# A change to a kernel

A Trainium2 kernel in Tile for eight cores. Each change is traced through the code before it is run; then its result is given, and at the end why.

## The inputs

From the reference program:

~~~python
D_MODEL = 1024
BATCH = 1
SEQ = 256
DEPTH = 1
DEC_BATCH = 1
DEC_SEQ = 512
PAST_LEN = 128
GRID_W = 64
D_MIX = D_MODEL
D_ATTN = D_MIX // 2
D_CONV = D_MIX - D_ATTN
HEAD_DIM = 64
N_HEADS = D_ATTN // HEAD_DIM
NA_ROWS_MAX = 8
NA_COLS = 16
CONV_WIDTH = 31
N_GROUPS = 4
EXPERTS_PER_GROUP = 8
N_EXPERTS = N_GROUPS * EXPERTS_PER_GROUP
TOP_K = 2
D_EXPERT = D_MODEL // 2
MOE_BLOCK = 128
EPS = 1e-6
D_IN = 3 * D_ATTN + 2 * D_CONV
kernel_name = 'hymba_natten_conformer_hmoe_encoder'
_drawn_inputs = setup_float32
def setup_float32(seed: int = 0) -> dict:
    key = jax.random.key(0)
    ks = jax.random.split(key, 24)
    f32 = jnp.float32
    nrm = lambda k, s, sc: jax.random.normal(k, s, f32) * sc
    return {
        'x_prompt': nrm(ks[0], (BATCH, SEQ, D_MODEL), 1.0),
        'x_sample': nrm(ks[1], (DEC_BATCH, DEC_SEQ, D_MODEL), 1.0),
        'norm1_g': 1.0 + nrm(ks[2], (DEPTH, D_MODEL), 0.02),
        'w_in': nrm(ks[3], (DEPTH, D_MODEL, D_IN), D_MODEL ** -0.5),
        'rpb': nrm(ks[4], (DEPTH, N_HEADS, 2 * NA_ROWS_MAX - 1, 2 * NA_COLS - 1), 0.1),
        'attn_out_g': 1.0 + nrm(ks[5], (DEPTH, D_ATTN), 0.02),
        'conv_w': nrm(ks[6], (DEPTH, CONV_WIDTH, D_CONV), CONV_WIDTH ** -0.5),
        'conv_b': nrm(ks[7], (DEPTH, D_CONV), 0.02),
        'conv_ln_g': 1.0 + nrm(ks[8], (DEPTH, D_CONV), 0.02),
        'conv_ln_b': nrm(ks[9], (DEPTH, D_CONV), 0.02),
        'conv_out_g': 1.0 + nrm(ks[10], (DEPTH, D_CONV), 0.02),
        'w_out': nrm(ks[11], (DEPTH, D_MIX, D_MODEL), D_MIX ** -0.5),
        'norm2_g': 1.0 + nrm(ks[12], (DEPTH, D_MODEL), 0.02),
        'w_group': nrm(ks[13], (DEPTH, D_MODEL, N_GROUPS), D_MODEL ** -0.5),
        'b_group': nrm(ks[14], (DEPTH, N_GROUPS), 0.01),
        'w_expert': nrm(ks[15], (DEPTH, N_GROUPS, D_MODEL, EXPERTS_PER_GROUP), D_MODEL ** -0.5),
        'b_expert': nrm(ks[16], (DEPTH, N_GROUPS, EXPERTS_PER_GROUP), 0.01),
        'w_e_gate': nrm(ks[17], (DEPTH, N_EXPERTS, D_MODEL, D_EXPERT), D_MODEL ** -0.5),
        'w_e_up': nrm(ks[18], (DEPTH, N_EXPERTS, D_MODEL, D_EXPERT), D_MODEL ** -0.5),
        'w_e_down': nrm(ks[19], (DEPTH, N_EXPERTS, D_EXPERT, D_MODEL), D_EXPERT ** -0.5),
        'final_g': 1.0 + nrm(ks[20], (D_MODEL,), 0.02),
    }
def setup_float32(seed=0):
    import zlib
    import numpy as np
    out = dict(_drawn_inputs(seed))
    spreads = {}
    factors = {'conv_ln_g': 2.76,
     'conv_out_g': 2.671,
     'b_group': 15.766,
     'b_expert': 15.764,
     'final_g': 8.711,
     'attn_out_g': 4.898,
     'conv_ln_b': 5.516,
     'norm2_g': 3.916}
    for name, (base, spread) in spreads.items():
        noise = np.random.default_rng([zlib.crc32(name.encode()), seed]).standard_normal(out[name].shape)
        drawn = base * np.exp(spread * noise) if base else spread * noise
        out[name] = __import__('jax').numpy.asarray(drawn.astype(out[name].dtype))
    for name, factor in factors.items():
        out[name] = (out[name] * factor).astype(out[name].dtype)
    return out
def setup_inputs():
    return {k: jnp.asarray(v).astype(jnp.bfloat16) for k, v in setup_float32(0).items()}
~~~

## The kernel

This version passes the check below.

~~~python
from contextlib import ExitStack
import numpy as np
import concourse.bass as bass
import concourse.tile as tile
from concourse import mybir
F32 = mybir.dt.float32
F16 = mybir.dt.float16
BF = mybir.dt.bfloat16
I32 = mybir.dt.int32
U32 = mybir.dt.uint32
ALU = mybir.AluOpType
AF = mybir.ActivationFunctionType
AX = mybir.AxisListType
GROUPS = [list(range(8))]
EPS = 1e-6
NEG = -60000.0
CAP = 128
BIG = 1024.0
def input_shard_spec():
    c8 = ("core_a", "core_b", "hbm")
    return {
        "rpb": (None, c8, None, None),
        "conv_w": (None, None, c8),
        "conv_b": (None, c8),
    }
def _consts():
    i = np.arange(128)
    eye = np.eye(128)
    ps = np.zeros((128, 128))
    ps[127 - ((i // 8) % 8 * 16 + i // 64 * 8 + i % 8), i] = 1.0
    pp = np.zeros((128, 128))
    pp[127 - ((i // 8) % 4 * 32 + i // 32 * 8 + i % 8), i] = 1.0
    masks = []
    for t in (0, 1, 3):
        col = 16 * t + 15 - (i % 16)
        cs = np.clip(col - 8, 0, 48)[:, None]
        key = (16 * t - 8 + np.arange(32))[None, :]
        masks.append(np.where((key >= cs) & (key < cs + 16), 0.0, NEG))
    for t in range(2):
        col = 32 * t + 31 - (i % 32)
        cs = np.clip(col - 8, 0, 48)[:, None]
        key = (32 * t - 8 + np.arange(48))[None, :]
        masks.append(np.where((key >= cs) & (key < cs + 16), 0.0, NEG))
    iota = np.broadcast_to(i[None, :], (128, 128))
    tok = ((i // 16) * 96 + i % 16)[:, None] + 16 * np.arange(6)[None, :]
    parts = [
        ("ident", eye), ("idst", np.tile(np.eye(64), (2, 1))), ("perm_s", ps), ("perm_p", pp),
        ("ms0", masks[0]), ("ms1", masks[1]), ("ms2", masks[2]), ("mp0", masks[3]), ("mp1", masks[4]),
        ("iota", iota), ("tri", (i[:, None] < i[None, :]).astype(float)), ("ones", np.ones((128, 128))),
        ("tok", tok - BIG),
    ]
    off, o = {}, 0
    for n, a in parts:
        off[n] = (o, a.shape[1])
        o += a.shape[1]
    return np.concatenate([a for _, a in parts], axis=1).astype(np.float16), off
def kernel(tc, ins, outs):
    nc = tc.nc
    V, S, T, G, Y = nc.vector, nc.scalar, nc.tensor, nc.gpsimd, nc.sync
    x_s, x_p = ins["x_sample"][0], ins["x_prompt"][0]
    out_p, out_s = outs[0][0], outs[1][0]
    cnp, coff = _consts()
    ctx = ExitStack()
    ctx.enter_context(nc.allow_non_contiguous_dma(reason="small parameter vectors"))
    kp = ctx.enter_context(tc.sbuf_pool(name="keep", bufs=1))
    wk = ctx.enter_context(tc.sbuf_pool(name="work", bufs=1))
    dp = ctx.enter_context(tc.tile_pool(name="dram", bufs=1, space=bass.MemoryType.DRAM))
    pst = ExitStack()
    p1 = pst.enter_context(tc.sbuf_pool(name="p1", bufs=1))
    pid_s = S.partition_id()
    pid_y = Y.partition_id()
    cst_d = nc.inline_tensor(cnp, name="cst16")
    cst = kp.tile([128, cnp.shape[1]], F16, name="cst")
    def C(n):
        return cst[:, coff[n][0]:coff[n][0] + coff[n][1]]
    ident, iota, ones16 = C("ident"), C("iota"), C("ones")
    xt = [p1.tile([128, 1024], BF, name=f"x{i}") for i in range(6)]
    xsv = x_s.rearrange("(r a c) f -> a r (c f)", r=8, a=8)
    xpv = x_p.rearrange("(r a c) f -> a r (c f)", r=4, a=8)
    wraw = p1.tile([128, 8, 5, 64], BF, name="wraw")
    wv = ins["w_in"][0].rearrange("(k p) (s c) -> p k s c", p=128, s=5)
    def load_x(i):
        if i < 4:
            for a in range(2):
                Y.dma_start(out=xt[i][64 * a:64 * a + 64], in_=xsv[2 * i + a].rearrange("r (c f) -> r c f", c=8))
        else:
            for a in range(4):
                Y.dma_start(out=xt[i][32 * a:32 * a + 32], in_=xpv[4 * (i - 4) + a].rearrange("r (c f) -> r c f", c=8))
    rp = p1.tile([1, 544], BF, name="rp")
    V.memset(rp[:], 0.0)
    S.dma_start(out=rp[:, 16:481], in_=ins["rpb"][0].rearrange("h a b -> h (a b)"))
    pk = p1.tile([48, 128], BF, name="pk")
    V.memset(pk[:], 0.0)
    cwv = ins["conv_w"][0]
    load_x(0)
    S.dma_start(out=cst[:], in_=cst_d[:, :])
    G.dma_start(out=pk[0:8, :], in_=ins["norm1_g"][0].rearrange("(k p) -> k p", p=128))
    load_x(1)
    S.dma_start(out=wraw[:, :, 0, :], in_=wv[:, :, 0, bass.ds(pid_s * 64, 64)])
    S.dma_start(out=wraw[:, :, 1, :], in_=wv[:, :, 1, bass.ds(pid_s * 64, 64)])
    scr = dp.tile([1, 544], BF, name="scr")
    G.dma_start(out=scr[:], in_=rp[:])
    load_x(2)
    for s in (3, 4):
        S.dma_start(out=wraw[:, :, s, :], in_=wv[:, :, s, bass.ds(pid_s * 64, 64)])
    load_x(3)
    S.dma_start(out=wraw[:, :, 2, :], in_=wv[:, :, 2, bass.ds(pid_s * 64, 64)])
    G.dma_start(out=pk[8:24, 0:64], in_=cwv[0:31:2, :])
    G.dma_start(out=pk[8:23, 64:128], in_=cwv[1:31:2, :])
    G.dma_start(out=pk[24:28, :], in_=ins["conv_out_g"][0].rearrange("(k p) -> k p", p=128))
    G.dma_start(out=pk[28:32, :], in_=ins["attn_out_g"][0].rearrange("(k p) -> k p", p=128))
    load_x(4)
    load_x(5)
    bs = p1.tile([128, 8, 32], BF, name="bs")
    bp = p1.tile([128, 4, 48], BF, name="bp")
    sa = scr[:]
    for r in range(8):
        (S if r % 2 else G).dma_start(out=bs[16 * r:16 * r + 16],
                    in_=bass.AP(sa.tensor, sa.offset + 16 - 8 + 31 * r, [[1, 16], [31, 8], [1, 32]]))
    for r in range(4):
        (S if r % 2 else G).dma_start(out=bp[32 * r:32 * r + 32],
                    in_=bass.AP(sa.tensor, sa.offset + 16 + 4 * 31 - 24 + 31 * r, [[1, 32], [31, 4], [1, 48]]))
    cb = wk.tile([128, 64], BF, name="cb")
    G.dma_start(out=cb[:], in_=ins["conv_b"][:, :].to_broadcast([128, 64]))
    g2k = wk.tile([128, 8], BF, name="g2k")
    wrb = wk.tile([128, 8, 36], BF, name="wrb")
    xo = wk.tile([96, 1024], BF, name="xo")
    lng = wk.tile([96, 512], BF, name="lng")
    lnb = wk.tile([96, 512], BF, name="lnb")
    fg = wk.tile([96, 1024], BF, name="fg")
    g2r = wk.tile([96, 1024], BF, name="g2r")
    rb = wk.tile([96, 36], BF, name="rb")
    G.dma_start(out=lng[:], in_=ins["conv_ln_g"][:, :].to_broadcast([96, 512]))
    G.dma_start(out=lnb[:], in_=ins["conv_ln_b"][:, :].to_broadcast([96, 512]))
    G.dma_start(out=g2k[:], in_=ins["norm2_g"][0].rearrange("(p k) -> p k", k=8))
    G.dma_start(out=wrb[:, :, 0:4], in_=ins["w_group"][0].rearrange("(p k) g -> p k g", k=8))
    for g in range(4):
        G.dma_start(out=wrb[:, :, 4 + 8 * g:12 + 8 * g], in_=ins["w_expert"][0][g].rearrange("(p k) e -> p k e", k=8))
    G.dma_start(out=rb[:, 0:4], in_=ins["b_group"][:, :].to_broadcast([96, 4]))
    G.dma_start(out=rb[:, 4:36], in_=ins["b_expert"][:, :, :].rearrange("l g e -> l (g e)").to_broadcast([96, 32]))
    G.dma_start(out=g2r[:], in_=ins["norm2_g"][:, :].to_broadcast([96, 1024]))
    G.dma_start(out=fg[:], in_=ins["final_g"][:].unsqueeze(0).to_broadcast([96, 1024]))
    Y.dma_start(out=xo[0:64], in_=x_s.rearrange("(t s) f -> t s f", t=4)[:, bass.ds(pid_y * 16, 16), :])
    Y.dma_start(out=xo[64:96], in_=x_p.rearrange("(t s) f -> t s f", t=2)[:, bass.ds(pid_y * 16, 16), :])
    hist = []
    def wload(out, in_):
        d = Y.dma_start(out=out, in_=in_)
        if len(hist) >= 3:
            tc.add_manual_dep(d.ins, hist[-3].ins.name,
                              mybir.DependencyInfo(mybir.DependencyClass.Sync, mybir.DependencyReason.DATA), reason="pace")
        hist.append(d)
    wo_r = wk.tile([128, 8, 1024], BF, name="wo_r")
    wov = ins["w_out"][0].rearrange("(k p) f -> p k f", p=128)
    for h in range(4):
        k0 = (4 + 2 * h) % 8
        wload(wo_r[:, k0:k0 + 2, :], wov[:, k0:k0 + 2, :])
    wg, wu, wd = [], [], []
    for g in range(4):
        e = bass.ds(pid_y + 8 * g, 1)
        for lst, key, kk in ((wg, "w_e_gate", 8), (wu, "w_e_up", 8), (wd, "w_e_down", 4)):
            a = kp.tile([128, kk, 4096 // kk], BF, name=f"{key}{g}")
            src = ins[key][0][e].rearrange("e (k p) f -> p (e k) f", p=128)
            for h in range(2):
                wload(a[:, kk // 2 * h:kk // 2 * (h + 1), :], src[:, kk // 2 * h:kk // 2 * (h + 1), :])
            lst.append(a)
    mhalf = kp.tile([128, 1], F32, name="mhalf")
    G.memset(mhalf[:], -0.5)
    onesb = kp.tile([128, 1], F16, name="onesb")
    G.memset(onesb[:], 1.0)
    zz = p1.tile([128, 832], F16, name="zz")
    G.memset(zz[:], 0.0)
    ident32 = kp.tile([128, 128], F32, name="ident32")
    identb = kp.tile([128, 128], BF, name="identb")
    zero = wk.tile([128, 1024], BF, name="zero")
    G.memset(zero[:], 0.0)
    accD = dp.tile([768, 1024], BF, name="accD")
    HD = dp.tile([768, 1024], BF, name="HD")
    junkw = kp.tile([128, 1], F32, name="junkw")
    def rpow(dst, src, mul, pool, tag, n=96):
        t = pool.tile([n, 1], F32, name=f"rp{tag}", bufs=2)
        V.tensor_scalar(t[:], src, mul, EPS, ALU.mult, ALU.add)
        G.tensor_tensor(dst, t[:], mhalf[0:n], ALU.pow)
    hT = p1.tile([128, 8, 768], F16, name="hT")
    wf = wraw[:].bitcast(F16)
    send_a = wk.tile([64, 8, 96], F16, name="send_a")
    send_c = wk.tile([128, 6, 64], F16, name="send_c")
    with tc.psum_pool(name="ps1", bufs=1) as ps:
        pkp = ps.tile([128, 48], BF, name="tp", bufs=2)
        V.tensor_copy(identb[:], ident)
        T.transpose(pkp[:], pk[:], identb[0:48, 0:48])
        pkt = kp.tile([128, 48], F32, name="pkt")
        V.tensor_copy(pkt[:], pkp[:])
        for s in (0, 1, 3, 4, 2):
            for k in range(8):
                (G if k % 2 else V).tensor_scalar(wf[:, k, s], wraw[:, k, s], pkt[:, k:k + 1], None, ALU.mult)
        for i in range(6):
            ss = p1.tile([128, 1], F32, name="ss", bufs=2)
            junk = p1.tile([128, 1024], BF, name="junk", bufs=1)
            S.activation(junk[:], xt[i][:], AF.Square, accum_out=ss[:])
            rs = p1.tile([128, 1], F32, name="rs", bufs=2)
            rpow(rs[:], ss[:], 1.0 / 1024, p1, "x", 128)
            xn = p1.tile([128, 1024], F16, name="xn", bufs=2)
            V.tensor_scalar(xn[:], xt[i][:], rs[:], None, ALU.mult)
            tp = ps.tile([128, 8, 128], F16, name="tp", bufs=2)
            for k in range(8):
                T.transpose(tp[:, k, :], xn[:, 128 * k:128 * k + 128], ident)
            V.tensor_copy(hT[:, :, 128 * i:128 * i + 128], tp[:])
        cwh = p1.tile([128, 16], F16, name="cwh")
        G.tensor_scalar(cwh[:], pkt[:, 8:24], 0.5, None, ALU.mult)
        dg = p1.tile([128, 16, 64], F16, name="dg")
        G.tensor_tensor(dg[:], C("idst").unsqueeze(1).to_broadcast([128, 16, 64]),
                        cwh[:].unsqueeze(2).to_broadcast([128, 16, 64]), ALU.mult)
        bm_s, bm_p = [], []
        for n in range(3):
            t = p1.tile([128, 8, 32], F16, name=f"bms{n}")
            G.tensor_tensor(t[:], bs[:], C(f"ms{n}").unsqueeze(1).to_broadcast([128, 8, 32]), ALU.add)
            bm_s.append(t)
        for n in range(2):
            t = p1.tile([128, 4, 48], F16, name=f"bmp{n}")
            G.tensor_tensor(t[:], bp[:], C(f"mp{n}").unsqueeze(1).to_broadcast([128, 4, 48]), ALU.add)
            bm_p.append(t)
        qT = p1.tile([64, 768], F16, name="qT")
        kT = p1.tile([64, 768], F16, name="kT")
        zzs = zz[:, 0:542]
        zzp = zz[:, 544:832]
        for j in range(3):
            o, n = 256 * j, 256
            pq = ps.tile([128, 512], F32, name="mm", bufs=4)
            for k in range(8):
                T.matmul(pq[:, 0:n], wf[:, k, 0:2, :], hT[:, k, o:o + n], start=(k == 0), stop=(k == 7))
            V.tensor_scalar(qT[:, o:o + n], pq[0:64, 0:n], 0.125, None, ALU.mult)
            S.copy(kT[:, o:o + n], pq[64:128, 0:n])
            pz = ps.tile([128, 512], F32, name="mm", bufs=4)
            na = 4 if j < 2 else 8
            nr = 8 if j < 2 else 4
            for k in range(8):
                T.matmul(pz[:, 0:n], wf[:, k, 3:5, :], hT[:, k, o:o + n].rearrange("p (a r c) -> p r a c", a=na, c=8),
                         start=(k == 0), stop=(k == 7))
            th = p1.tile([64, 256], F32, name="th", bufs=2)
            S.activation(th[:], pz[64:128, 0:n], AF.Tanh, scale=0.5)
            w = 8 * na
            for half, d in ((0, 15), (64, 14)):
                zo = d + (32 * j if j < 2 else 544)
                dst = zz[half:half + 64, zo:zo + 64 * (nr - 1) + w]
                dst = bass.AP(dst.tensor, dst.offset, [list(dst.ap[0]), [64, nr], [1, w]])
                V.scalar_tensor_tensor(dst, th[:].rearrange("p (r c) -> p r c", r=nr), 1.0,
                                       pz[0:64, 0:n].rearrange("p (r c) -> p r c", r=nr), ALU.add, ALU.mult)
        pc = ps.tile([128, 6, 64], F32, name="mm", bufs=4)
        for t in range(6):
            o = 128 * t if t < 4 else 544 + 128 * (t - 4)
            for i in range(16):
                T.matmul(pc[:, t, :], zz[:, o + 2 * i:o + 2 * i + 128], dg[:, i, :], start=(i == 0), stop=(i == 15))
        V.tensor_tensor(send_c[:], pc[:], cb[:].unsqueeze(1).to_broadcast([128, 6, 64]), ALU.add)
        pv = ps.tile([128, 8, 64], F32, name="mm", bufs=4)
        vt = p1.tile([128, 8, 64], F16, name="vt")
        blocks = {}
        spec = [("s", 8, 24), ("s", 24, 40), ("s", 40, 56), ("s", 0, 8), ("s", 56, 64), ("p", 24, 40), ("p", 0, 24), ("p", 40, 64)]
        for b, (w, c0, c1) in enumerate(spec):
            nr = 8 if w == "s" else 4
            m = nr * (c1 - c0)
            o = (0 if w == "s" else 512) + nr * c0
            blocks[(w, c0, c1)] = (b, m)
            for k in range(8):
                T.matmul(pv[0:m, b, :], hT[:, k, o:o + m], wf[:, k, 2, :], start=(k == 0), stop=(k == 7))
        S.copy(vt[:, 0:3, :], pv[:, 0:3, :])
        S.copy(vt[0:64, 3:6, :], pv[0:64, 3:6, :])
        S.copy(vt[0:96, 6:8, :], pv[0:96, 6:8, :])
        sav = send_a[:].rearrange("p (r i) (t q) -> p t r i q", r=2, t=6)
        jobs = []
        for i in range(4):
            bl = [[("s", 0, 8), ("s", 8, 24)], [("s", 8, 24), ("s", 24, 40)], [("s", 24, 40), ("s", 40, 56)], [("s", 40, 56), ("s", 56, 64)]][i]
            jobs.append(("s", i, qT[:, 128 * i:128 * i + 128], kT[:, 0:512], 8, 16 * i - 8, bm_s[(0, 1, 1, 2)[i]], bl))
        for i in range(2):
            bl = [[("p", 0, 24), ("p", 24, 40)], [("p", 24, 40), ("p", 40, 64)]][i]
            jobs.append(("p", i, qT[:, 512 + 128 * i:640 + 128 * i], kT[:, 512:768], 4, 32 * i - 8, bm_p[i], bl))
        for (w, i, q, kk, nr, base, bm, bl) in jobs:
            lo, hi = bl[0][1], bl[1][2]
            nk = hi - lo
            a0 = lo - base
            sc = ps.tile([128, nr * nk], F32, name="mm", bufs=4)
            T.matmul(sc[:], C("perm_" + w), bm[:, :, a0:a0 + nk].rearrange("p r (a c) -> p a r c", c=8), start=True, stop=False)
            T.matmul(sc[:], q, kk[:, nr * lo:nr * hi], start=False, stop=True)
            nm = p1.tile([128, 1], F32, name="nm", bufs=2)
            V.tensor_reduce(nm[:], sc[:], AX.X, ALU.max, negate=True)
            pp = p1.tile([128, nr * nk], F16, name=f"pp{w}{nk}", bufs=2)
            rsum = p1.tile([128, 1], F32, name="rsum", bufs=2)
            S.activation(pp[:], sc[:], AF.Exp, bias=nm[:], accum_out=rsum[:])
            rr = p1.tile([128, 1], F32, name="rr", bufs=2)
            V.reciprocal(rr[:], rsum[:])
            pn = p1.tile([128, nr * nk], F16, name=f"pn{w}{nk}", bufs=2)
            V.tensor_scalar(pn[:], pp[:], rr[:], None, ALU.mult)
            pt = ps.tile([128, 2, 128], F16, name="tp", bufs=2)
            ptb = p1.tile([128, 2, 128], F16, name="ptb", bufs=2)
            ot = ps.tile([64, 128], F32, name="ot", bufs=2)
            for n, key in enumerate(bl):
                b, m = blocks[key]
                T.transpose(pt[0:m, n, :], pn[:, nr * (key[1] - lo):nr * (key[2] - lo)], ident)
                (S.copy if n else V.tensor_copy)(ptb[0:m, n, :], pt[0:m, n, :])
                T.matmul(ot[:], vt[0:m, b, :], ptb[0:m, n, :].rearrange("p (a r c) -> p r a c", r=nr, c=8), start=(n == 0), stop=(n == 1))
            if w == "s":
                V.tensor_copy(sav[:, 0:4, :, i, :], ot[:].rearrange("p (t r q) -> p t r q", t=4, r=2))
            else:
                ov = ot[:].rearrange("p (t r c q) -> p t r c q", t=2, r=2, c=2)
                for r in range(2):
                    (V.tensor_copy if r else S.copy)(sav[:, 4:6, r, 2 * i:2 * i + 2, :], ov[:, :, r])
    ra8 = wk.tile([64, 8, 96], F16, name="ra8")
    ra = wk.tile([128, 4, 96], F16, name="ra")
    rc = wk.tile([96, 8, 64], F16, name="rc")
    with tc.collective(replica_groups=GROUPS, shared_outs=[rc[:]], sems=1) as cc:
        n2 = cc.remote_dma_broadcast_einops(rc[:], send_c[:], remote_sem=cc.sems[0],
                                            rearrange="R (S q) t f -> S (t q) R f", sizes={"q": 16, "t": 6})
        cc.wait_inc(cc.sems[0], n2, acquire=[rc[:]])
    with tc.collective(replica_groups=GROUPS, shared_outs=[ra8[:]], sems=1) as cc:
        n1 = cc.remote_dma_broadcast_einops(ra8[:], send_a[:], remote_sem=cc.sems[0], rearrange="R p S f -> S p R f")
        cc.wait_inc(cc.sems[0], n1, acquire=[ra8[:]])
    pst.close()
    mid = ExitStack()
    pa = mid.enter_context(tc.sbuf_pool(name="pa", bufs=1))
    p2 = pst.enter_context(tc.sbuf_pool(name="p2", bufs=1))
    V.tensor_copy(ident32[:], ident)
    wo = wo_r[:].bitcast(F16)
    for k in range(8):
        G.tensor_scalar(wo[:, k], wo_r[:, k], pkt[:, (28 + k if k < 4 else 20 + k):(29 + k if k < 4 else 21 + k)], None, ALU.mult)
    g2f = wk.tile([128, 8], F32, name="g2f")
    G.tensor_copy(g2f[:], g2k[:])
    wr = wk.tile([128, 8, 36], F32, name="wr")
    G.tensor_tensor(wr[:], wrb[:], g2f[:].unsqueeze(2).to_broadcast([128, 8, 36]), ALU.mult)
    y = pa.tile([96, 1024], F32, name="y")
    hb = pa.tile([96, 1024], BF, name="hb")
    info = wk.tile([96, 8, 4], F16, name="info")
    with tc.psum_pool(name="ps2", bufs=1) as ps:
        rcf = rc[:].rearrange("p a b -> p (a b)")
        st = p2.tile([96, 6], F32, name="st")
        V.bn_stats(st[:], rcf)
        mv = p2.tile([96, 2], F32, name="mv")
        V.bn_aggr(mv[:], st[:])
        rsd = p2.tile([96, 1], F32, name="rsd")
        rpow(rsd[:], mv[:, 1:2], 1.0, p2, "c")
        c1 = p2.tile([96, 512], F16, name="c1")
        V.tensor_scalar(c1[:], rcf, mv[:, 0:1], rsd[:], ALU.subtract, ALU.mult)
        c2 = p2.tile([96, 512], F32, name="c2")
        V.tensor_tensor(c2[:], c1[:], lng[:], ALU.mult)
        c3 = p2.tile([96, 512], F32, name="c3")
        V.tensor_tensor(c3[:], c2[:], lnb[:], ALU.add)
        c4 = p2.tile([96, 512], F32, name="c4")
        S.activation(c4[:], c3[:], AF.Tanh, scale=0.5)
        c5 = p2.tile([96, 512], F32, name="c5")
        sc4 = p2.tile([96, 1], F32, name="sc4")
        V.scalar_tensor_tensor(c5[:], c4[:], 1.0, c3[:], ALU.add, ALU.mult)
        S.activation(c4[:], c5[:], AF.Square, accum_out=sc4[:])
        s_c = p2.tile([96, 1], F32, name="s_c")
        rpow(s_c[:], sc4[:], 1.0 / 2048, p2, "c")
        c6 = p2.tile([96, 512], F16, name="c6")
        V.tensor_scalar(c6[:], c5[:], s_c[:], 0.5, ALU.mult, ALU.mult)
        ctp = ps.tile([128, 4, 96], F16, name="ctp")
        for k in range(4):
            T.transpose(ctp[:, k, :], c6[:, 128 * k:128 * k + 128], ident[0:96, 0:96])
        cT = p2.tile([128, 4, 96], F16, name="cT")
        V.tensor_copy(cT[:], ctp[:])
        for h in range(2):
            hs = slice(512 * h, 512 * h + 512)
            pm = ps.tile([96, 512], F32, name="pm", bufs=2)
            for k in range(4):
                T.matmul(pm[:], cT[:, k, :], wo[:, 4 + k, hs], start=(k == 0), stop=(k == 3))
            V.tensor_tensor(y[:, hs], pm[:], xo[:, hs], ALU.add)
        V.tensor_copy(ra[0:64], ra8[:, 0:8:2, :])
        V.tensor_copy(ra[64:128], ra8[:, 1:8:2, :])
        asq = p2.tile([128, 4, 96], F16, name="asq")
        S.activation(asq[:], ra[:], AF.Square)
        pss = ps.tile([96, 1], F32, name="pss", bufs=1)
        for r in range(4):
            T.matmul(pss[:], asq[:, r, :], onesb[:], start=(r == 0), stop=(r == 3))
        s_a = p2.tile([96, 1], F32, name="s_a")
        rpow(s_a[:], pss[:], 1.0 / 512, p2, "a")
        yss = p2.tile([96, 2], F32, name="yss")
        yT = p2.tile([128, 8, 96], F32, name="yT")
        for h in range(2):
            hs = slice(512 * h, 512 * h + 512)
            pm = ps.tile([96, 512], F32, name="pm", bufs=2)
            for r in range(4):
                T.matmul(pm[:], ra[:, r, :], wo[:, r, hs], start=(r == 0), stop=(r == 3))
            V.scalar_tensor_tensor(y[:, hs], pm[:], s_a[:], y[:, hs], ALU.mult, ALU.add)
            jy = p2.tile([96, 512], F32, name="jy", bufs=1)
            S.activation(jy[:], y[:, hs], AF.Square, accum_out=yss[:, h:h + 1])
        ysum = p2.tile([96, 1], F32, name="ysum")
        V.tensor_tensor(ysum[:], yss[:, 0:1], yss[:, 1:2], ALU.add)
        r2 = wk.tile([96, 1], F32, name="r2")
        rpow(r2[:], ysum[:], 1.0 / 1024, p2, "y")
        V.scalar_tensor_tensor(hb[:], y[:], r2[:], g2r[:], ALU.mult, ALU.mult)
        for h in range(2):
            yp = ps.tile([128, 4, 96], F32, name="yp", bufs=2)
            for k in range(4):
                T.transpose(yp[:, k, :], y[:, bass.ds(4 * h + k, 128, step=8)], ident32[0:96, 0:96])
            S.copy(yT[:, 4 * h:4 * h + 4, :], yp[:])
        pl = ps.tile([96, 36], F32, name="pl")
        for k in range(8):
            T.matmul(pl[:], yT[:, k, :], wr[:, k, :], start=(k == 0), stop=(k == 7))
        L = p2.tile([96, 36], F32, name="L")
        V.scalar_tensor_tensor(L[:], pl[:], r2[:], rb[:], ALU.mult, ALU.add)
    ngm = p2.tile([96, 1], F32, name="ngm")
    V.tensor_reduce(ngm[:], L[:, 0:4], AX.X, ALU.max, negate=True)
    ge = p2.tile([96, 4], F32, name="ge")
    gs = p2.tile([96, 1], F32, name="gs")
    S.activation(ge[:], L[:, 0:4], AF.Exp, bias=ngm[:], accum_out=gs[:])
    pen = p2.tile([96, 4], F32, name="pen")
    V.tensor_scalar(pen[:], L[:, 0:4], ngm[:], 0.0, ALU.add, ALU.is_lt)
    em = p2.tile([96, 4, 8], F32, name="em")
    V.scalar_tensor_tensor(em[:], pen[:].unsqueeze(2).to_broadcast([96, 4, 8]), -1e30,
                           L[:, 4:36].rearrange("p (g e) -> p g e", g=4), ALU.mult, ALU.add)
    emf = em[:].rearrange("p g e -> p (g e)")
    top = p2.tile([96, 8], F32, name="top")
    V.max(top[:], emf)
    nv1 = p2.tile([96, 1], F32, name="nv1")
    V.tensor_scalar(nv1[:], top[:, 0:1], -1.0, None, ALU.mult)
    ee = p2.tile([96, 32], F32, name="ee")
    S.activation(ee[:], emf, AF.Exp, bias=nv1[:])
    gsel = p2.tile([96, 32], F32, name="gsel")
    den = p2.tile([96, 1], F32, name="den")
    V.scalar_tensor_tensor(gsel[:], emf, top[:, 1:2], ee[:], ALU.is_ge, ALU.mult, accum_out=den[:])
    dd = p2.tile([96, 1], F32, name="dd")
    V.tensor_scalar(dd[:], den[:], gs[:], None, ALU.mult)
    coef = p2.tile([96, 1], F32, name="coef")
    V.reciprocal(coef[:], dd[:])
    V.tensor_scalar(info[:].rearrange("p s g -> p g s"), gsel[:].rearrange("p (g s) -> p g s", g=4),
                    coef[:], None, ALU.mult)
    rt = wk.tile([128, 6, 4], F16, name="rt")
    with tc.collective(replica_groups=GROUPS, shared_outs=[HD[:], rt[:]], sems=2) as cc:
        n1 = cc.remote_dma_broadcast_einops(HD[:], hb[:], remote_sem=cc.sems[0], repeat="R p f -> S (R p) f")
        n2 = cc.remote_dma_broadcast_einops(rt[:], info[:], remote_sem=cc.sems[1],
                                            rearrange="R (t q) S f -> S (R q) t f", sizes={"q": 16, "t": 6})
        cc.wait_inc(cc.sems[1], n2, acquire=[rt[:]])
        cc.wait_inc(cc.sems[0], n1, acquire=[HD[:]])
    pst.close()
    p3 = pst.enter_context(tc.sbuf_pool(name="p3", bufs=1))
    for t in range(6):
        (S if t % 2 else G).dma_start(out=accD[128 * t:128 * t + 128, :], in_=zero[:])
    m16 = p3.tile([128, 6, 4], F16, name="m16")
    V.tensor_scalar(m16[:], rt[:], 0.0, None, ALU.is_gt)
    posm = p3.tile([128, 6, 4], F32, name="posm")
    cnt = p3.tile([128, 4], F32, name="cnt")
    ti = p3.tile([128, 6, 4, 2], F16, name="ti")
    V.tensor_copy(ti[:, :, :, 0], C("tok").unsqueeze(2).to_broadcast([128, 6, 4]))
    V.tensor_copy(ti[:, :, :, 1], rt[:])
    def ffn(ps, g, xcol, ydst, gate, nb=2):
        pg = ps.tile([128, 4, 128], F32, name="pg", bufs=nb)
        pu = ps.tile([128, 4, 128], F32, name="pu", bufs=nb)
        for f in range(4):
            for dst, w in ((pg, wg[g]), (pu, wu[g])):
                for k in range(8):
                    T.matmul(dst[:, f, :], w[:, k, 128 * f:128 * f + 128], xcol(k), start=(k == 0), stop=(k == 7))
        sg = p3.tile([128, 4, 128], F32, name="sgl", bufs=nb)
        S.activation(sg[:], pg[:], AF.Silu)
        hid = p3.tile([128, 4, 128], BF, name="hid", bufs=nb)
        V.tensor_tensor(hid[:], sg[:], pu[:], ALU.mult)
        for h in range(2):
            py = ps.tile([128, 512], F32, name="py", bufs=2)
            for f in range(4):
                T.matmul(py[:], hid[:, f, :], wd[g][:, f, 512 * h:512 * h + 512], start=(f == 0), stop=(f == 3))
            if h:
                S.activation(ydst[:, 512 * h:512 * h + 512], py[:], AF.Copy, scale=gate)
            else:
                V.tensor_scalar(ydst[:, 512 * h:512 * h + 512], py[:], gate, None, ALU.mult)
    def tile_round(ps, g, nb=2):
        sel = p3.tile([128, 6, CAP], F16, name="sel", bufs=nb)
        for t in range(6):
            V.tensor_scalar(sel[:, t, :], iota, posm[:, t, g:g + 1], None, ALU.is_equal)
        pi = ps.tile([128, 2], F32, name="sm", bufs=1)
        for t in range(6):
            T.matmul(pi[:], sel[:, t, :], ti[:, t, g, :], start=(t == 0), stop=(t == 5))
        idx = p3.tile([128, 1], U32, name=f"idx{nb}", bufs=4)
        V.tensor_scalar(idx[:], pi[:, 0:1], BIG, None, ALU.add)
        gate = p3.tile([128, 1], F32, name=f"gate{nb}", bufs=4)
        V.tensor_copy(gate[:], pi[:, 1:2])
        xr = p3.tile([128, 1024], BF, name=f"xr{nb}", bufs=4)
        G.memset(xr[:], 0.0)
        G.indirect_dma_start(xr[:], None, HD[:], bass.IndirectOffsetOnAxis(ap=idx[:], axis=0),
                             bounds_check=767, oob_is_err=False)
        tp = ps.tile([128, 8, 128], BF, name="tp", bufs=1)
        for k in range(8):
            T.transpose(tp[:, k, :], xr[:, 128 * k:128 * k + 128], identb[:])
        xg = p3.tile([128, 8, 128], BF, name="xg", bufs=nb)
        V.tensor_copy(xg[:], tp[:])
        yb = p3.tile([128, 1024], BF, name="yb", bufs=nb)
        ffn(ps, g, lambda k: xg[:, k, :], yb, gate[:], nb)
        G.indirect_dma_start(accD[:], bass.IndirectOffsetOnAxis(ap=idx[:], axis=0), yb[:], None,
                             bounds_check=767, oob_is_err=False)
    S.activation(junkw[:], mhalf[:], AF.Silu)
    with tc.psum_pool(name="ps3", bufs=1) as ps:
        pp_ = ps.tile([128, 6, 4], F32, name="sm", bufs=1)
        T.matmul(pp_[:], C("tri"), m16[:], start=True, stop=False, skip_group_check=True)
        for t in range(5):
            T.matmul(pp_[:, t + 1:6, :], ones16, m16[:, t, :].unsqueeze(1).to_broadcast([128, 5 - t, 4]),
                     start=False, stop=(t == 4), skip_group_check=True)
        V.scalar_tensor_tensor(posm[:], pp_[:], 1.0, m16[:], ALU.add, ALU.mult)
        V.tensor_scalar(posm[:], posm[:], -1.0, None, ALU.add)
        pcn = ps.tile([128, 4], F32, name="sm", bufs=1)
        for t in range(6):
            T.matmul(pcn[:], ones16, m16[:, t, :], start=(t == 0), stop=(t == 5))
        V.tensor_copy(cnt[:], pcn[:])
        for g in range(4):
            tile_round(ps, g)
    xr = p3.tile([128, 4], F32, name="xrnd")
    V.tensor_scalar(xr[:], cnt[:], float(CAP), None, ALU.is_gt)
    for j in range(2, 6):
        V.scalar_tensor_tensor(xr[:], cnt[:], float(CAP * j), xr[:], ALU.is_gt, ALU.add)
    xi = p3.tile([1, 5], I32, name="xi")
    V.tensor_copy(xi[:, 0:4], xr[0:1, :])
    xm = p3.tile([1, 1], F32, name="xm")
    V.tensor_reduce(xm[:], xr[0:1, :], AX.X, ALU.max)
    V.tensor_copy(xi[:, 4:5], xm[:])
    over = nc.values_load(xi[0:1, 4:5], min_val=0, max_val=5)
    with tc.If(over > 0):
        for g in range(4):
            n = nc.values_load(xi[0:1, g:g + 1], min_val=0, max_val=5)
            with tc.For_i(0, n):
                V.tensor_scalar(posm[:, :, g], posm[:, :, g], -float(CAP), None, ALU.add)
                with tc.psum_pool(name=f"psx{g}", bufs=1) as ps:
                    tile_round(ps, g)
    pst.close()
    p4 = pst.enter_context(tc.sbuf_pool(name="p4", bufs=1))
    rcv = p4.tile([96, 8, 1024], BF, name="rcv")
    with tc.collective(replica_groups=GROUPS, shared_outs=[rcv[:]], sems=1) as cc:
        n1 = cc.remote_dma_broadcast_einops(rcv[:], accD[:], remote_sem=cc.sems[0],
                                            rearrange="R (S p) f -> S p R f", sizes={"S": 8})
        cc.wait_inc(cc.sems[0], n1, acquire=[rcv[:]])
    z = p4.tile([96, 1024], F32, name="z")
    zss = p4.tile([96, 2], F32, name="zss")
    with tc.psum_pool(name="ps5", bufs=1) as ps:
        for h in range(2):
            hs = slice(512 * h, 512 * h + 512)
            pz = ps.tile([96, 512], F32, name="pz", bufs=2)
            for r in range(8):
                T.matmul(pz[:], identb[0:96, 0:96], rcv[:, r, hs], start=(r == 0), stop=(r == 7))
            V.tensor_tensor(z[:, hs], pz[:], y[:, hs], ALU.add)
            jz = p4.tile([96, 512], F32, name="jz", bufs=2)
            S.activation(jz[:], z[:, hs], AF.Square, accum_out=zss[:, h:h + 1])
    zsum = p4.tile([96, 1], F32, name="zsum")
    V.tensor_tensor(zsum[:], zss[:, 0:1], zss[:, 1:2], ALU.add)
    r3 = p4.tile([96, 1], F32, name="r3")
    rpow(r3[:], zsum[:], 1.0 / 1024, p4, "z")
    o = p4.tile([96, 1024], BF, name="o")
    V.scalar_tensor_tensor(o[:], z[:], r3[:], fg[:], ALU.mult, ALU.mult)
    oall = p4.tile([96, 8, 1024], BF, name="oall")
    with tc.collective(replica_groups=GROUPS, shared_outs=[oall[:]], sems=1) as cc:
        n1 = cc.remote_dma_broadcast_einops(oall[:], o[:], remote_sem=cc.sems[0], repeat="R p f -> S p R f")
        cc.wait_inc(cc.sems[0], n1, acquire=[oall[:]])
    for t in range(6):
        dst = out_s if t < 4 else out_p
        tt = t if t < 4 else t - 4
        (Y if t % 2 else S).dma_start(
            out=dst[128 * tt:128 * tt + 128, :].rearrange("(r q) f -> q r f", r=8), in_=oall[16 * t:16 * t + 16])
    pst.close()
    mid.close()
    ctx.close()
~~~

## The check

Each version is built for the chip and then run in the instruction-level simulator with its race detector on. The run must end, and the outputs must be finite and agree with the reference within bounds. A version can fail by a data race, a semaphore race, a deadlock, NaN or inf, wrong values, a read of memory that it has not written, or a refusal by the build. The simulator fills memory that was never written with NaN and refuses most reads of bytes that still belong to an earlier tile. Tile gives a tile its slot at its first write; tiles of one tag take their slots in the order in which the code first writes them, while other ready work may be reordered; a deadlock over slots is found when the kernel is built.

## Change 1, to the kernel above

~~~diff
--- before.py
+++ after.py
@@ -75,73 +75,73 @@
         return cst[:, coff[n][0]:coff[n][0] + coff[n][1]]
     ident, iota, ones16 = C("ident"), C("iota"), C("ones")
     xt = [p1.tile([128, 1024], BF, name=f"x{i}") for i in range(6)]
-    xsv = x_s.rearrange("(r a c) f -> a r (c f)", r=8, a=8)
-    xpv = x_p.rearrange("(r a c) f -> a r (c f)", r=4, a=8)
     wraw = p1.tile([128, 8, 5, 64], BF, name="wraw")
     wv = ins["w_in"][0].rearrange("(k p) (s c) -> p k s c", p=128, s=5)
     def load_x(i):
         if i < 4:
-            for a in range(2):
-                Y.dma_start(out=xt[i][64 * a:64 * a + 64], in_=xsv[2 * i + a].rearrange("r (c f) -> r c f", c=8))
+            src = x_s.rearrange("(r i c) f -> i r c f", r=8, i=4)[i]
         else:
-            for a in range(4):
-                Y.dma_start(out=xt[i][32 * a:32 * a + 32], in_=xpv[4 * (i - 4) + a].rearrange("r (c f) -> r c f", c=8))
-    rp = p1.tile([1, 544], BF, name="rp")
+            src = x_p.rearrange("(r i c) f -> i r c f", r=4, i=2)[i - 4]
+        Y.dma_start(out=xt[i][:], in_=src)
+    def load_w(s):
+        S.dma_start(out=wraw[:, :, s, :], in_=wv[:, :, s, bass.ds(pid_s * 64, 64)])
+    rp = p1.tile([15, 80], BF, name="rp")
     V.memset(rp[:], 0.0)
-    S.dma_start(out=rp[:, 16:481], in_=ins["rpb"][0].rearrange("h a b -> h (a b)"))
     pk = p1.tile([48, 128], BF, name="pk")
     V.memset(pk[:], 0.0)
     cwv = ins["conv_w"][0]
     load_x(0)
-    S.dma_start(out=cst[:], in_=cst_d[:, :])
+    S.dma_start(out=rp[:, 24:55], in_=ins["rpb"][0][0])
     G.dma_start(out=pk[0:8, :], in_=ins["norm1_g"][0].rearrange("(k p) -> k p", p=128))
-    load_x(1)
-    S.dma_start(out=wraw[:, :, 0, :], in_=wv[:, :, 0, bass.ds(pid_s * 64, 64)])
-    S.dma_start(out=wraw[:, :, 1, :], in_=wv[:, :, 1, bass.ds(pid_s * 64, 64)])
-    scr = dp.tile([1, 544], BF, name="scr")
-    G.dma_start(out=scr[:], in_=rp[:])
-    load_x(2)
-    for s in (3, 4):
-        S.dma_start(out=wraw[:, :, s, :], in_=wv[:, :, s, bass.ds(pid_s * 64, 64)])
-    load_x(3)
-    S.dma_start(out=wraw[:, :, 2, :], in_=wv[:, :, 2, bass.ds(pid_s * 64, 64)])
     G.dma_start(out=pk[8:24, 0:64], in_=cwv[0:31:2, :])
     G.dma_start(out=pk[8:23, 64:128], in_=cwv[1:31:2, :])
     G.dma_start(out=pk[24:28, :], in_=ins["conv_out_g"][0].rearrange("(k p) -> k p", p=128))
     G.dma_start(out=pk[28:32, :], in_=ins["attn_out_g"][0].rearrange("(k p) -> k p", p=128))
+    S.dma_start(out=cst[:], in_=cst_d[:, :])
+    load_w(0)
+    load_x(1)
+    load_w(1)
+    load_x(2)
+    load_w(3)
+    load_x(3)
+    load_w(4)
+    scr_s = dp.tile([15, 16, 32], BF, name="scr_s")
+    scr_p = dp.tile([7, 32, 48], BF, name="scr_p")
+    G.dma_start(out=scr_s[:], in_=bass.AP(rp[:].tensor, rp[:].offset + 16, [list(rp[:].ap[0]), [1, 16], [1, 32]]))
+    rq = rp[4:11, :]
+    G.dma_start(out=scr_p[:], in_=bass.AP(rq.tensor, rq.offset, [list(rq.ap[0]), [1, 32], [1, 48]]))
     load_x(4)
+    load_w(2)
     load_x(5)
     bs = p1.tile([128, 8, 32], BF, name="bs")
     bp = p1.tile([128, 4, 48], BF, name="bp")
-    sa = scr[:]
-    for r in range(8):
-        (S if r % 2 else G).dma_start(out=bs[16 * r:16 * r + 16],
-                    in_=bass.AP(sa.tensor, sa.offset + 16 - 8 + 31 * r, [[1, 16], [31, 8], [1, 32]]))
-    for r in range(4):
-        (S if r % 2 else G).dma_start(out=bp[32 * r:32 * r + 32],
-                    in_=bass.AP(sa.tensor, sa.offset + 16 + 4 * 31 - 24 + 31 * r, [[1, 32], [31, 4], [1, 48]]))
+    sa = scr_s[:]
+    Y.dma_start(out=bs[:], in_=bass.AP(sa.tensor, sa.offset, [[32, 128], [512, 8], [1, 32]]))
+    sa = scr_p[:]
+    Y.dma_start(out=bp[:], in_=bass.AP(sa.tensor, sa.offset, [[48, 128], [1536, 4], [1, 48]]))
     cb = wk.tile([128, 64], BF, name="cb")
-    G.dma_start(out=cb[:], in_=ins["conv_b"][:, :].to_broadcast([128, 64]))
+    Y.dma_start(out=cb[:], in_=ins["conv_b"][:, :].to_broadcast([128, 64]))
     g2k = wk.tile([128, 8], BF, name="g2k")
-    wrb = wk.tile([128, 8, 36], BF, name="wrb")
+    wrb = wk.tile([128, 288], BF, name="wrb")
     xo = wk.tile([96, 1024], BF, name="xo")
     lng = wk.tile([96, 512], BF, name="lng")
     lnb = wk.tile([96, 512], BF, name="lnb")
     fg = wk.tile([96, 1024], BF, name="fg")
     g2r = wk.tile([96, 1024], BF, name="g2r")
     rb = wk.tile([96, 36], BF, name="rb")
-    G.dma_start(out=lng[:], in_=ins["conv_ln_g"][:, :].to_broadcast([96, 512]))
-    G.dma_start(out=lnb[:], in_=ins["conv_ln_b"][:, :].to_broadcast([96, 512]))
-    G.dma_start(out=g2k[:], in_=ins["norm2_g"][0].rearrange("(p k) -> p k", k=8))
-    G.dma_start(out=wrb[:, :, 0:4], in_=ins["w_group"][0].rearrange("(p k) g -> p k g", k=8))
-    for g in range(4):
-        G.dma_start(out=wrb[:, :, 4 + 8 * g:12 + 8 * g], in_=ins["w_expert"][0][g].rearrange("(p k) e -> p k e", k=8))
-    G.dma_start(out=rb[:, 0:4], in_=ins["b_group"][:, :].to_broadcast([96, 4]))
-    G.dma_start(out=rb[:, 4:36], in_=ins["b_expert"][:, :, :].rearrange("l g e -> l (g e)").to_broadcast([96, 32]))
-    G.dma_start(out=g2r[:], in_=ins["norm2_g"][:, :].to_broadcast([96, 1024]))
-    G.dma_start(out=fg[:], in_=ins["final_g"][:].unsqueeze(0).to_broadcast([96, 1024]))
+    Y.dma_start(out=lng[:], in_=ins["conv_ln_g"][:, :].to_broadcast([96, 512]))
+    Y.dma_start(out=lnb[:], in_=ins["conv_ln_b"][:, :].to_broadcast([96, 512]))
     Y.dma_start(out=xo[0:64], in_=x_s.rearrange("(t s) f -> t s f", t=4)[:, bass.ds(pid_y * 16, 16), :])
     Y.dma_start(out=xo[64:96], in_=x_p.rearrange("(t s) f -> t s f", t=2)[:, bass.ds(pid_y * 16, 16), :])
+    def late_params():
+        Y.dma_start(out=g2k[:], in_=ins["norm2_g"][0].rearrange("(p k) -> p k", k=8))
+        Y.dma_start(out=wrb[:, 0:32], in_=ins["w_group"][0].rearrange("(p k) g -> p (k g)", k=8))
+        Y.dma_start(out=wrb[:, 32:288].rearrange("p (g x) -> p g x", g=4),
+                    in_=ins["w_expert"][0].rearrange("g (p k) e -> p g (k e)", k=8))
+        Y.dma_start(out=rb[:, 0:4], in_=ins["b_group"][:, :].to_broadcast([96, 4]))
+        Y.dma_start(out=rb[:, 4:36], in_=ins["b_expert"][:, :, :].rearrange("l g e -> l (g e)").to_broadcast([96, 32]))
+        Y.dma_start(out=g2r[:], in_=ins["norm2_g"][:, :].to_broadcast([96, 1024]))
+        Y.dma_start(out=fg[:], in_=ins["final_g"][:].unsqueeze(0).to_broadcast([96, 1024]))
     hist = []
     def wload(out, in_):
         d = Y.dma_start(out=out, in_=in_)
@@ -154,6 +154,11 @@
     for h in range(4):
         k0 = (4 + 2 * h) % 8
         wload(wo_r[:, k0:k0 + 2, :], wov[:, k0:k0 + 2, :])
+    late_params()
+    zero = wk.tile([128, 1024], BF, name="zero")
+    V.memset(zero[:], 0.0)
+    accD = dp.tile([768, 1024], BF, name="accD")
+    HD = dp.tile([768, 1024], BF, name="HD")
     wg, wu, wd = [], [], []
     for g in range(4):
         e = bass.ds(pid_y + 8 * g, 1)
@@ -163,6 +168,10 @@
             for h in range(2):
                 wload(a[:, kk // 2 * h:kk // 2 * (h + 1), :], src[:, kk // 2 * h:kk // 2 * (h + 1), :])
             lst.append(a)
+        if g == 1:
+            for t in range(3):
+                wload(accD[256 * t:256 * t + 256, :].rearrange("(t p) f -> p t f", t=2),
+                      zero[:].unsqueeze(1).to_broadcast([128, 2, 1024]))
     mhalf = kp.tile([128, 1], F32, name="mhalf")
     G.memset(mhalf[:], -0.5)
     onesb = kp.tile([128, 1], F16, name="onesb")
@@ -171,10 +180,9 @@
     G.memset(zz[:], 0.0)
     ident32 = kp.tile([128, 128], F32, name="ident32")
     identb = kp.tile([128, 128], BF, name="identb")
-    zero = wk.tile([128, 1024], BF, name="zero")
-    G.memset(zero[:], 0.0)
-    accD = dp.tile([768, 1024], BF, name="accD")
-    HD = dp.tile([768, 1024], BF, name="HD")
+    xrow = [kp.tile([128, 1024], BF, name=f"xrow{g}") for g in range(4)]
+    for g in range(4):
+        G.memset(xrow[g][:], 0.0)
     junkw = kp.tile([128, 1], F32, name="junkw")
     def rpow(dst, src, mul, pool, tag, n=96):
         t = pool.tile([n, 1], F32, name=f"rp{tag}", bufs=2)
@@ -191,8 +199,7 @@
         pkt = kp.tile([128, 48], F32, name="pkt")
         V.tensor_copy(pkt[:], pkp[:])
         for s in (0, 1, 3, 4, 2):
-            for k in range(8):
-                (G if k % 2 else V).tensor_scalar(wf[:, k, s], wraw[:, k, s], pkt[:, k:k + 1], None, ALU.mult)
+            (G if s == 2 else V).tensor_tensor(wf[:, :, s], wraw[:, :, s], pkt[:, 0:8].unsqueeze(2).to_broadcast([128, 8, 64]), ALU.mult)
         for i in range(6):
             ss = p1.tile([128, 1], F32, name="ss", bufs=2)
             junk = p1.tile([128, 1024], BF, name="junk", bufs=1)
@@ -203,7 +210,8 @@
             V.tensor_scalar(xn[:], xt[i][:], rs[:], None, ALU.mult)
             tp = ps.tile([128, 8, 128], F16, name="tp", bufs=2)
             for k in range(8):
-                T.transpose(tp[:, k, :], xn[:, 128 * k:128 * k + 128], ident)
+                T.transpose(tp[:, k, :].rearrange("p (a r c) -> p r a c", r=8 if i < 4 else 4, c=8),
+                            xn[:, 128 * k:128 * k + 128], ident)
             V.tensor_copy(hT[:, :, 128 * i:128 * i + 128], tp[:])
         cwh = p1.tile([128, 16], F16, name="cwh")
         G.tensor_scalar(cwh[:], pkt[:, 8:24], 0.5, None, ALU.mult)
@@ -320,11 +328,15 @@
     V.tensor_copy(ident32[:], ident)
     wo = wo_r[:].bitcast(F16)
     for k in range(8):
-        G.tensor_scalar(wo[:, k], wo_r[:, k], pkt[:, (28 + k if k < 4 else 20 + k):(29 + k if k < 4 else 21 + k)], None, ALU.mult)
+        V.tensor_scalar(wo[:, k], wo_r[:, k], pkt[:, (28 + k if k < 4 else 20 + k):(29 + k if k < 4 else 21 + k)], None, ALU.mult)
     g2f = wk.tile([128, 8], F32, name="g2f")
     G.tensor_copy(g2f[:], g2k[:])
     wr = wk.tile([128, 8, 36], F32, name="wr")
-    G.tensor_tensor(wr[:], wrb[:], g2f[:].unsqueeze(2).to_broadcast([128, 8, 36]), ALU.mult)
+    G.tensor_tensor(wr[:, :, 0:4], wrb[:, 0:32].rearrange("p (k g) -> p k g", k=8),
+                    g2f[:].unsqueeze(2).to_broadcast([128, 8, 4]), ALU.mult)
+    for g in range(4):
+        G.tensor_tensor(wr[:, :, 4 + 8 * g:12 + 8 * g], wrb[:, 32 + 64 * g:96 + 64 * g].rearrange("p (k e) -> p k e", k=8),
+                        g2f[:].unsqueeze(2).to_broadcast([128, 8, 8]), ALU.mult)
     y = pa.tile([96, 1024], F32, name="y")
     hb = pa.tile([96, 1024], BF, name="hb")
     info = wk.tile([96, 8, 4], F16, name="info")
@@ -423,6 +435,7 @@
     V.reciprocal(coef[:], dd[:])
     V.tensor_scalar(info[:].rearrange("p s g -> p g s"), gsel[:].rearrange("p (g s) -> p g s", g=4),
                     coef[:], None, ALU.mult)
+    S.activation(junkw[0:96], coef[:], AF.Silu)
     rt = wk.tile([128, 6, 4], F16, name="rt")
     with tc.collective(replica_groups=GROUPS, shared_outs=[HD[:], rt[:]], sems=2) as cc:
         n1 = cc.remote_dma_broadcast_einops(HD[:], hb[:], remote_sem=cc.sems[0], repeat="R p f -> S (R p) f")
@@ -432,8 +445,6 @@
         cc.wait_inc(cc.sems[0], n1, acquire=[HD[:]])
     pst.close()
     p3 = pst.enter_context(tc.sbuf_pool(name="p3", bufs=1))
-    for t in range(6):
-        (S if t % 2 else G).dma_start(out=accD[128 * t:128 * t + 128, :], in_=zero[:])
     m16 = p3.tile([128, 6, 4], F16, name="m16")
     V.tensor_scalar(m16[:], rt[:], 0.0, None, ALU.is_gt)
     posm = p3.tile([128, 6, 4], F32, name="posm")
@@ -441,13 +452,23 @@
     ti = p3.tile([128, 6, 4, 2], F16, name="ti")
     V.tensor_copy(ti[:, :, :, 0], C("tok").unsqueeze(2).to_broadcast([128, 6, 4]))
     V.tensor_copy(ti[:, :, :, 1], rt[:])
-    def ffn(ps, g, xcol, ydst, gate, nb=2):
+    sr = [T.shape_register(g) for g in range(4)]
+    ci = p3.tile([1, 4], I32, name="ci")
+    def load_n(g):
+        n = nc.values_load(ci[0:1, g:g + 1], engines=[mybir.EngineType.PE], min_val=1, max_val=CAP)
+        T.move_shape([sr[g]], [[(1, n)]])
+    def ffn(ps, g, xcol, ydst, gate, nb=2, clean=False):
         pg = ps.tile([128, 4, 128], F32, name="pg", bufs=nb)
         pu = ps.tile([128, 4, 128], F32, name="pu", bufs=nb)
+        if clean:
+            V.memset(pg[:], 0.0)
+            V.memset(pu[:], 0.0)
+        load_n(g)
         for f in range(4):
             for dst, w in ((pg, wg[g]), (pu, wu[g])):
                 for k in range(8):
-                    T.matmul(dst[:, f, :], w[:, k, 128 * f:128 * f + 128], xcol(k), start=(k == 0), stop=(k == 7))
+                    T.matmul(dst[:, f, :].shape_from_register(sr[g]), w[:, k, 128 * f:128 * f + 128], xcol(k).shape_from_register(sr[g]),
+                             start=(k == 0), stop=(k == 7))
         sg = p3.tile([128, 4, 128], F32, name="sgl", bufs=nb)
         S.activation(sg[:], pg[:], AF.Silu)
         hid = p3.tile([128, 4, 128], BF, name="hid", bufs=nb)
@@ -460,7 +481,7 @@
                 S.activation(ydst[:, 512 * h:512 * h + 512], py[:], AF.Copy, scale=gate)
             else:
                 V.tensor_scalar(ydst[:, 512 * h:512 * h + 512], py[:], gate, None, ALU.mult)
-    def tile_round(ps, g, nb=2):
+    def tile_round(ps, g, nb=2, clean=False):
         sel = p3.tile([128, 6, CAP], F16, name="sel", bufs=nb)
         for t in range(6):
             V.tensor_scalar(sel[:, t, :], iota, posm[:, t, g:g + 1], None, ALU.is_equal)
@@ -471,8 +492,7 @@
         V.tensor_scalar(idx[:], pi[:, 0:1], BIG, None, ALU.add)
         gate = p3.tile([128, 1], F32, name=f"gate{nb}", bufs=4)
         V.tensor_copy(gate[:], pi[:, 1:2])
-        xr = p3.tile([128, 1024], BF, name=f"xr{nb}", bufs=4)
-        G.memset(xr[:], 0.0)
+        xr = xrow[g]
         G.indirect_dma_start(xr[:], None, HD[:], bass.IndirectOffsetOnAxis(ap=idx[:], axis=0),
                              bounds_check=767, oob_is_err=False)
         tp = ps.tile([128, 8, 128], BF, name="tp", bufs=1)
@@ -481,10 +501,9 @@
         xg = p3.tile([128, 8, 128], BF, name="xg", bufs=nb)
         V.tensor_copy(xg[:], tp[:])
         yb = p3.tile([128, 1024], BF, name="yb", bufs=nb)
-        ffn(ps, g, lambda k: xg[:, k, :], yb, gate[:], nb)
+        ffn(ps, g, lambda k: xg[:, k, :], yb, gate[:], nb, clean)
         G.indirect_dma_start(accD[:], bass.IndirectOffsetOnAxis(ap=idx[:], axis=0), yb[:], None,
                              bounds_check=767, oob_is_err=False)
-    S.activation(junkw[:], mhalf[:], AF.Silu)
     with tc.psum_pool(name="ps3", bufs=1) as ps:
         pp_ = ps.tile([128, 6, 4], F32, name="sm", bufs=1)
         T.matmul(pp_[:], C("tri"), m16[:], start=True, stop=False, skip_group_check=True)
@@ -497,8 +516,9 @@
         for t in range(6):
             T.matmul(pcn[:], ones16, m16[:, t, :], start=(t == 0), stop=(t == 5))
         V.tensor_copy(cnt[:], pcn[:])
+        V.tensor_scalar(ci[:], cnt[0:1, :], 1.0, float(CAP), ALU.max, ALU.min)
         for g in range(4):
-            tile_round(ps, g)
+            tile_round(ps, g, 2, g < 2)
     xr = p3.tile([128, 4], F32, name="xrnd")
     V.tensor_scalar(xr[:], cnt[:], float(CAP), None, ALU.is_gt)
     for j in range(2, 6):
@@ -514,8 +534,10 @@
             n = nc.values_load(xi[0:1, g:g + 1], min_val=0, max_val=5)
             with tc.For_i(0, n):
                 V.tensor_scalar(posm[:, :, g], posm[:, :, g], -float(CAP), None, ALU.add)
+                V.tensor_scalar(cnt[0:1, g:g + 1], cnt[0:1, g:g + 1], -float(CAP), None, ALU.add)
+                V.tensor_scalar(ci[:, g:g + 1], cnt[0:1, g:g + 1], 1.0, float(CAP), ALU.max, ALU.min)
                 with tc.psum_pool(name=f"psx{g}", bufs=1) as ps:
-                    tile_round(ps, g)
+                    tile_round(ps, g, 2, True)
     pst.close()
     p4 = pst.enter_context(tc.sbuf_pool(name="p4", bufs=1))
     rcv = p4.tile([96, 8, 1024], BF, name="rcv")
~~~

### Trace

1. The hunks, in the diff's order.
   - `load_x` makes one DMA per tile with partition order (r, c) in place of (a, r, c). `load_w` wraps the weight loads.
   - `rp` becomes [15, 80]. `scr` is replaced by `scr_s` [15,16,32] and `scr_p` [7,32,48]. `bs` and `bp` are each read by one DMA.
   - `wrb` becomes flat [128, 288]. Parameter loads move to Y, some of them into `late_params`.
   - `zero` is set by V, and `accD` is zeroed through `wload` after g == 1. The old zeroing after the routing exchange goes.
   - Four `xrow` tiles of 2 KiB are added to `keep`, and the per-round `xr` and its memset go.
   - `wf` is scaled by one broadcast `tensor_tensor` per s.
   - The x transposes write a permuted output.
   - `wo` scaling moves to V, and `wr` is built from the flat `wrb`.
   - The Silu warm-up reads `coef`.
   - `sr`, `ci`, `load_n` and the `clean` flag are added. Gate and up matmuls take a register shape. The overflow loop updates `cnt` and `ci`.

2. Token order. For i < 4 the new partition is 16r + c16, with c16 = 8a + c. Transposed column 16r + 8a + c goes to `"p (a r c) -> p r a c"`, position 64a + 8r + c, which is the old partition number. For the prompt, r = 4 and c32 = 8a + c, so column 32r + 8a + c goes to 32a + 8r + c, again the old order. Does the permuted 2-byte transpose break the pair rule of the Trainium skill's PSUM page, where slots go two at a time into one word? Innermost runs are 8 elements, even and starting at multiples of 16 bytes. Each pair is an aligned word.

3. Sample bias. Old: `bs[16r+i, j, k]` read table row r+j, column i+k-8. New: `scr_s[a,i,k]` is `rp[a, 16+i+k]`, and the table starts at column 24, so the column is i+k-8. `bs` partition p = 16r+i has offset 32p = 512r + 32i, and j adds 512j, giving row r+j. Last: r = 7, j = 7 is row 14, the last of 15. The largest `rp` column is 16+15+31 = 62, below 80.

4. Prompt bias. `rq` starts at row 4 and column 0, so the table column is i+k-24 and the row is 4+r+j, as before. Rows r+j reach 6 of 7, and the column reaches 31+47 = 78 of 80. `V.memset(rp[:], 0.0)` covers the pads, and out-of-window values are finite and masked. The source repeats elements, which the Trainium skill's DMA page allows for a source.

5. Router weights. `wrb[:, 0:32]` holds (k g), and `wrb[:, 32+64g : 96+64g]` holds (k e) for group g. The new `wr` multiplies view them so: four columns at 0, then eight at 4+8g. 4 + 32 = 36 columns are all written. `rb`, `g2r`, `fg` and `g2k` keep their contents and are written before their readers in program order.

6. `accD`. t = 0, 1, 2 cover rows 0-255, 256-511 and 512-767, so all 768 are zeroed from `zero`, which V sets first. The scatters come later on the same tile, so the tile dependencies hold them back. The manual edge points to an earlier DMA, `hist[-3]`, so no cycle arises.

7. Weight scaling. Each `tensor_tensor` reads bf16 and writes f16 over the same bytes with the same element order and size, as the old per-k form did. V and G work in SBUF only here. `pkt[:, 0:8]` is the same per-k scale.

8. Space. `xrow` adds 8 KiB to `keep`. `keep` is near 109 KB (96 KiB of expert weights, 2060 B of constants, 8192 B of `xrow`), `work` near 35 KB and `p1` near 55 KB, about 199 KB against about 208 KiB. This leaves over 10 KB. PSUM in `ps3` stays pg 2, pu 2, py 2, tp 1, sm 1 = 8 banks.

9. `xrow`. Each is zeroed once and gathered into once per g. Rows with out-of-range indices keep 0. In the overflow loop they keep older rows of the same tile, which are finite, with gate 0 and index 1024 so the scatter drops them. The old per-round memset is not needed.

10. Register shape. `ci` is `max(cnt, 1)` then `min(…, 128)`, an integer from 1 to 128. `load_n(g)` puts it on PE before the matmuls. Positions are 0 to cnt-1, so real tokens occupy the first n slots and no token is lost. With 768 tokens and two experts each over 32 experts, the mean count is 1536/32 = 48, so n is normally well below 128.

11. Who writes the rest of `pg` and `pu`? Each matmul now writes `dst[:, f, 0:n]`. `S.activation(sg[:], pg[:], AF.Silu)` and `V.tensor_tensor(hid[:], sg[:], pu[:], ALU.mult)` still read all 4 × 128 columns. With n = 48, columns 48-127 of each f, 320 of 512 words, are not written by the matmuls.

12. g = 0 and g = 1: `tile_round(ps, g, 2, g < 2)` passes clean = True, and `V.memset(pg[:], 0.0)` with the `pu` memset writes all 512 words before the matmuls. Does `start` destroy this? The Trainium skill's PSUM page says the first matmul's flag clears written-bits and not data, so the zeros remain. These two rounds are sound.

13. g = 2: `pg` and `pu` are new tiles of tags with two buffers. They take the slots that g = 0 or g = 1 released. clean is False, so the new tile's first write is a matmul of n columns. Columns n to 127 of every f were last written as part of the earlier round's tile. Is there any other writer? The lines between `ps.tile` and the Silu are `load_n` and the 64 matmuls, all of width n. None covers those columns.

14. Numerically the leftovers would be finite, and hidden columns beyond n only reach rows with gate 0 that are dropped. The check is stricter: it refuses most reads of bytes that still belong to an earlier tile. The Silu read of the g = 2 `pg` covers 4 × (128 - n) such words per partition. g = 3 repeats this. Only n = 128 would avoid it.

15. Overflow rounds pass clean True, and each opens its own pool, so they are covered. `cnt[0:1, g]` is lowered by 128 before `ci`, matching `posm`. Nothing further arises there.

16. Weighing. Layouts, bias tables, router weights and zeroing all close. The remaining fault is the full-width read of `pg` and `pu` at g = 2, on every schedule with n below 128. It rests on the simulator judging ownership by the columns actually written; were the full static width credited, the leftover data would be harmless. The forecast is a refused read of another tile's bytes in the third expert round.

Verdict before the run: it reads memory that it has not written, or goes out of bounds (chance of passing: 27 in 100).

### Result

The version read memory that it had not written, or went out of bounds.

~~~text
concourse.bass_interp.WorkerFailure: Worker process crashed during simulation: 1 (exit code 1), 2 (exit code 1), 3 (exit code 1), 4 (exit code 1), 5 (exit code 1), 6 (exit code 1), 7 (exit code 1), 8 (exit code 1)
Worker 1 raised RuntimeError: Attempt to read data for psum tensor pg_1265 (id: 59) accessed memory that's potentially conflicting with
- pg_999 (line 461, id: 47)
(The other workers' errors are in this exception's `raised`, and on stderr.)
~~~

## Trying a fix

Steps 13 and 14 found it: pg_1265 (id 59) is a gate tile written only n columns wide, and pg_999 (id 47) is the earlier `pg` whose words remain in its slot. Rounds 2 and 3 need the full-width zeroing that `g < 2` withholds, for `pu` too.

~~~diff
--- before.py
+++ after.py
@@ -519,5 +519,5 @@
         V.tensor_scalar(ci[:], cnt[0:1, :], 1.0, float(CAP), ALU.max, ALU.min)
         for g in range(4):
-            tile_round(ps, g, 2, g < 2)
+            tile_round(ps, g, 2, True)
     xr = p3.tile([128, 4], F32, name="xrnd")
     V.tensor_scalar(xr[:], cnt[:], float(CAP), None, ALU.is_gt)
~~~

All four main rounds now write all 512 words of `pg` and `pu` before the narrow matmuls, so the Silu and the `hid` product read only their own tiles. No space is added. Each new memset must wait for the earlier round's last reads of its slot, an order that closes no cycle. The remaining risk is a fault past the third round, in the overflow branch or the last exchanges, that the stop hid. Chance of passing: 88 in 100.

The patched version passed the check.

The run confirms that zeroing `pg` and `pu` in all four main rounds ends the refused read; the patched version was not run on a chip. It cures the fault: the words that Silu and `hid` read are now written in their own tiles. It gives up the two rounds without memsets that the change wanted at g = 2 and 3. By the code, the rows that the scatter keeps get the same values with or without these zeros, so the added memsets serve the check's rule on reads and not the results on a chip. Every call now passes True, so the `clean` flag could go. That the third round failed remains likely: the message names no g.

## Why change 1 failed

A tile owns only the bytes that it has written itself; this comes from the check's text and from the message. In the kernel above, the matmuls wrote `dst[:, f, :]` in full, so every word of the bank changed owner before the Silu.

By the code a chip would not be harmed: the leftovers are finite, and their rows get gate 0 and index 1024, beyond `bounds_check=767`. Not run.

The trace in hindsight. The forecast of a refused read was right. Step 13 decided it: with clean False the 64 matmuls (4 × 2 × 8) of width n are the only writers, and step 11 had set the full-width Silu read against them.

Recounted, and holding: with n = 48, 4 × 80 = 320 words; 1030 columns × 2 = 2060 B of constants; 12 × 8192 B = 96 KiB of weights; 8 PSUM banks.

Step 16 left open whether the simulator would credit the full static width; the message settles that it does not. The mean of 48 is an estimate, not a printed count.

To carry over. When a matmul's output width becomes a register value, compare the columns written with the columns that later instructions read, for every reuse of the PSUM slot and not only the first `bufs` rounds. Clearing the first tiles does not cover later tiles that take the same slots.
